# A change to a kernel

A Trainium2 kernel in raw Bass. Each change is traced through the code before it is run; then its result is given, and at the end why.

## The inputs

From the reference program:

~~~python
D_MODEL = 2048
BATCH = 1
SEQ = 256
DEPTH = 1
EPS = 1e-6
NSA_HEAD_DIM = 128
NSA_HEADS = D_MODEL // 256
NSA_KV_GROUPS = 2
NSA_HPG = NSA_HEADS // NSA_KV_GROUPS
NSA_WIDTH = NSA_HEADS * NSA_HEAD_DIM
NSA_KV_WIDTH = NSA_KV_GROUPS * NSA_HEAD_DIM
CMP_BLOCK = 32
CMP_STRIDE = 16
SLC_BLOCK = 64
SLC_TOPK = 16
WINDOW = 512
Q_BLOCK = 128
SEL_BIG = 1e6
RWKV_HEAD_DIM = 64
RWKV_HEADS = D_MODEL // 128
RWKV_WIDTH = RWKV_HEADS * RWKV_HEAD_DIM
W_RANK = 64
A_RANK = 64
G_RANK = 160
LNX_EPS = 64e-5
NSA_COLS = NSA_WIDTH + 6 * NSA_KV_WIDTH + 3 * NSA_HEADS
RWKV_COLS = 3 * RWKV_WIDTH + W_RANK + A_RANK + G_RANK
IN_COLS = NSA_COLS + RWKV_COLS
MIX_WIDTH = NSA_WIDTH + RWKV_WIDTH
MEM_TOKENS = 256
MEM_HEADS = 4
MEM_HEAD_DIM = D_MODEL // MEM_HEADS
N_GROUPS = 4
EXPERTS_PER_GROUP = 8
N_EXPERTS = N_GROUPS * EXPERTS_PER_GROUP
TOP_K_INNER = 2
EXPERT_FF = 256
kernel_name = "hymba_nsa_rwkv7_hiermoe_layer"
~~~

The reference program's inputs, by name, type and shape:

~~~text
x: float32 [1, 256, 2048]
mem: float32 [1, 256, 2048]
ln1_g: float32 [1, 2048]
w_in: float32 [1, 2048, 5944]
cmp_pos_k: float32 [1, 32, 128]
cmp_w1_k: float32 [1, 4096, 128]
cmp_w2_k: float32 [1, 128, 128]
cmp_pos_v: float32 [1, 32, 128]
cmp_w1_v: float32 [1, 4096, 128]
cmp_w2_v: float32 [1, 128, 128]
nsa_norm_g: float32 [1, 1024]
rwkv_mu: float32 [1, 3360]
rwkv_w0: float32 [1, 1024]
rwkv_w_up: float32 [1, 64, 1024]
rwkv_a0: float32 [1, 1024]
rwkv_a_up: float32 [1, 64, 1024]
rwkv_g_up: float32 [1, 160, 1024]
rwkv_k_k: float32 [1, 1024]
rwkv_k_a: float32 [1, 1024]
rwkv_r_k: float32 [1, 16, 64]
rwkv_lnx_g: float32 [1, 1024]
rwkv_lnx_b: float32 [1, 1024]
w_out: float32 [1, 2048, 2048]
ln_mem_g: float32 [1, 2048]
ln2_g: float32 [1, 2048]
wq_mem: float32 [1, 2048, 2048]
wk_mem: float32 [1, 2048, 2048]
wv_mem: float32 [1, 2048, 2048]
wo_mem: float32 [1, 2048, 2048]
ln3_g: float32 [1, 2048]
router_group_w: float32 [1, 2048, 4]
router_group_b: float32 [1, 4]
router_expert_w: float32 [1, 2048, 32]
router_expert_b: float32 [1, 32]
moe_w_gate: float32 [1, 32, 2048, 256]
moe_w_up: float32 [1, 32, 2048, 256]
moe_w_down: float32 [1, 32, 256, 2048]
lnf_g: float32 [2048]
~~~

## The kernel

This version passes the check below. Parts that the changes do not touch are left out, as marked.

~~~python
from contextlib import ExitStack
import concourse.bass as bass
from concourse import mybir
F32 = mybir.dt.float32
F32R = mybir.dt.float32r
I32 = mybir.dt.int32
ALU = mybir.AluOpType
ACT = mybir.ActivationFunctionType
AX = mybir.AxisListType
P = 128
T, D = 256, 2048
NT = T // P
NC = D // P
# ... lines 14 to 16 left out
CMP, STRIDE = 32, 16
NCMP = (T - CMP) // STRIDE + 1
KAPPA = 0.6065306597126334
# ... lines 20 to 25 stand in the diff
MH, MHD = 4, 512
NGR, EPG, NE, FF = 4, 8, 32, 256
CAP = P
UC = 256
RING = 4
# ... lines 31 to 38 left out
    def at(self, key):
        return self.sem, self.value[key]
    def mark(self, key):
        assert self.steps[self.n] == key, (self.steps[self.n], key)
        self.n += 1
        return self.sem, 1
def decoder_layer(nc, x_in, mem, ln1_g, w_in, cmp_pos_k, cmp_w1_k, cmp_w2_k, cmp_pos_v, cmp_w1_v,
# ... lines 46 to 50 left out
    with ctx:
        def sem(name):
            return ctx.enter_context(nc.semaphore(name))
        ARENA = 52992
        FIXED = 25280
        arenas = [ctx.enter_context(nc.sbuf_tensor("arena_fixed", [P, FIXED], F32)),
                  ctx.enter_context(nc.sbuf_tensor("arena_phases", [P, ARENA - FIXED], F32))]
# ... lines 58 to 64 left out
            def take(self, *dims):
                n = 1
                for d in dims:
                    n *= d
                assert self.at + n <= self.end, (self.at, n, self.end)
                k = int(self.at >= FIXED)
                assert k or self.at + n <= FIXED
                v = arenas[k][:, self.at - k * FIXED:self.at + n - k * FIXED]
                self.at += n
                if len(dims) == 1:
                    return v
                names = "abcde"[:len(dims)]
                kw = {c: d for c, d in zip(names[1:], dims[1:])}
                return v.rearrange(f"p ({' '.join(names)}) -> p {' '.join(names)}", **kw)
        UN = NC * UC
        fixed = Region(0, FIXED)
        ring = fixed.take(RING, UN)
        hT_at = fixed.at
        hT = fixed.take(NC, T)
        concat_at = fixed.at
        concatT = fixed.take(NC, T)
        ident = fixed.take(P)
# ... lines 87 to 93 stand in the diff
        maskc = fixed.take(2, 16)
        biasc = fixed.take(2, 16)
# ... lines 96 to 98 left out
        r1 = Region(start, ARENA)
        qT = r1.take(NH, T)
        kvc = r1.take(4, T)
# ... lines 102 to 110 stand in the diff
        wad = r1.take(2, T)
        gds = r1.take(2, T)
# ... lines 113 to 134 stand in the diff
        keep2 = r2.at
        biasw = r2.take(2, T)
# ... lines 137 to 172 left out
        r5.at = -(-r5.at // 8) * 8
# ... lines 174 to 181 left out
        G = take_over("gather_onehots", NT, P)
# ... lines 183 to 225 left out
        bank = [ctx.enter_context(nc.psum_tensor(f"bank{i}", [P, 512], F32)) for i in range(8)]
        def b2(i, n=2):
            return bank[i][:, :].rearrange("p (a b) -> p a b", a=n)
# ... lines 229 to 236 left out
        def rkv(g):
            for j in range(3):
                units.append((("rkv", g, j), win, R0 + j * RW + g * UC))
        rkv(0)
# ... lines 241 to 243 left out
        nsa_col.update({("kc", 0): 1024, ("vc", 0): 1280, ("ks", 0): 1536, ("vs", 0): 1792,
                        ("kw", 0): 2048, ("vw", 0): 2304})
# ... lines 246 to 255 stand in the diff
        units.append(("mem", "mem", 0))
        wkm = wk_mem[0].rearrange("(c p) n -> p c n", p=P)
# ... lines 258 to 285 left out
        dve_self, act_self, pool_self = sem("dve_self"), sem("act_self"), sem("pool_self")
# ... lines 287 to 299 left out
        pool_c = Progress(sem("pool_constants"), ["clear", "ident", "masks", "nsa", "moe"])
        pe_c = Progress(sem("pe_params"), ["prm"])
        dve_c = Progress(sem("dve_params"), ["prm", "mixm", "gds"])
        act_c = Progress(sem("act_params"), ["tm"])
# ... lines 304 to 329 stand in the diff
        dve_n = Progress(sem("dve_norm"), [k for n in NORMS for k in
                                           [(n, "var"), (n, "xn")] + [(n, "out", f) for f in range(fills[n])]]
# ... lines 332 to 342 left out
        act_a = Progress(sem("act_nsa"), ["hc", "th"] + [
# ... lines 344 to 376 left out
        def freed(u):
# ... lines 378 to 380 left out
            if key == "mem":
                return pe_n.at(("nm", 7))
# ... lines 383 to 389 stand in the diff
        def flat(ap):
            return ap.rearrange("p a b -> p (a b)")
        block = ctx.enter_context(nc.Block())
        @block.sync
        def _(sp):
            def load(u):
# ... lines 396 to 401 left out
                dst = unit_kc(s)
                if key in ("x", "mem"):
                    src = (x_in if key == "x" else mem)[0].rearrange("(t p) d -> p t d", p=P)
                    dst = slot(s).rearrange("p (t d) -> p t d", t=NT)
                elif key in ("w1k", "w1v"):
                    w1 = (cmp_w1_k if key == "w1k" else cmp_w1_v)[0]
                    src = w1.rearrange("(l d) f -> d l f", d=HD)
                    dst = slot(s).rearrange("p (l f) -> p l f", l=CMP)
                elif key == "misc":
                    sp.dma_start(dst[:, :, P:2 * P], win[:, :, R0 + 3 * RW:R0 + 3 * RW + P]).then_inc(s_gl[0], 16)
                    src, dst = win[:, :, R0 + 3 * RW + P:R0 + 3 * RW + 2 * P], dst[:, :, 0:P]
                elif key == "misc2":
                    sp.dma_start(dst[:, :, 0:24], win[:, :, 2560:2584]).then_inc(s_gl[1], 16)
                    src, dst = win[:, :, R0 + 3 * RW + 256:R0 + 3 * RW + 288], dst[:, :, 32:64]
                else:
                    src = wcols(src, c0)
                sp.dma_start(dst, src).then_inc(ring_full[s], 16)
# ... lines 419 to 423 left out
            for w, r, n in rows:
                src = (rwkv_r_k[0].rearrange("(a b) d -> a (b d)", b=2) if w is None
                       else w[0].rearrange("(a b) -> a b", b=P))
                sp.dma_start(tA[r:r + n, 0, 0:P], src).then_inc(s_prm, 16)
# ... lines 428 to 432 left out
            sp.dma_start(tB[28:60, 0, 0:P], cmp_pos_k[0]).then_inc(s_prm, 16)
            sp.dma_start(tB[60:92, 0, 0:P], cmp_pos_v[0]).then_inc(s_prm, 16)
# ... lines 435 to 527 left out
        def _(pe):
            def project(u, m):
                key = units[u][0]
                b, s, half, c = bank[order[u] % 2], u % RING, m // NC, m % NC
# ... lines 532 to 576 left out
            pe.wait_ge(*pool_c.at("ident"))
            pe.transpose(bank[2][:, 0:P], tA[:, 0, 0:P], ident)
            pe.transpose(bank[2][:, P:2 * P], tB[:, 0, 0:P], ident).then_inc(*pe_c.mark("prm"))
            norm_transposes("n1", x_slot, 8)
            pe.wait_ge(*dve_n.at(("n1", "out", 7)))
            for u in range(1, fill_of[0][0]):
                for m in range(2 * NC):
# ... lines 584 to 601 stand in the diff
                              start=True, stop=True)
                for pi in range(2):
                    mm = pe.matmul(bank[3][:, pi * T:pi * T + T], aup[0:64, pi * P:pi * P + P], wad[0:64, 1, :],
                                   start=True, stop=True)
                mm.then_inc(*pe_rw.mark(("wa", g)))
                gap()
                pe.wait_ge(*dve_rw.at(("kx2", g)))
                pe.matmul(bank[4][:, :], bd64, tG.rearrange("p a b -> p (a b)"), start=True, stop=True)\
# ... lines 610 to 706 stand in the diff
                pe.matmul(bank[6][:, :], bd64, tA.rearrange("p a b -> p (a b)"), start=True, stop=True)\
                  .then_inc(*pe_rw.mark(("mean", g)))
                gap()
# ... lines 710 to 720 stand in the diff
            pe.wait_ge(*pool_a.at("blk"))
            for i, key in enumerate(("w1k", "w1v")):
# ... lines 723 to 972 left out
        def _(act):
# ... lines 974 to 983 left out
            def copy_out(u):
# ... lines 985 to 995 left out
                elif key[0] == "rkv":
                    act.wait_ge(*(dve_rw.at(("mix", key[1] - 1)) if key[1] else dve_c.at("mixm")))
                    ins = nc.scalar.copy(zraw[:, 2 * key[2]:2 * key[2] + 2, 1:T + 1], b2(i))
                else:
                    j = key[1]
                    if key[0] == "mv":
                        dst = vm[:, :, j * UC:j * UC + UC]
                    elif key[0] in ("vs", "vw"):
                        dst = vsw[:, ("vs", "vw").index(key[0])]
                    else:
                        into, at = {"q": (qT, 2 * j), "mk": (kmT, 2 * j), "kc": (kvc, 0), "vc": (kvc, 2),
                                    "ks": (ksw, 0), "kw": (ksw, 2)}[key[0]]
                        dst = into[:, at:at + 2, :]
# ... lines 1009 to 1012 left out
            act.wait_ge(*pool_c.at("masks"))
# ... lines 1014 to 1018 left out
            A(gds[:, 0, :], z[:, 0, :], ACT.Tanh, scale=0.5)
            A(gds[0:32, 1, :], z[0:32, 3, :], ACT.Tanh, scale=0.5).then_inc(*act_c.mark("tm"))
            for u in first[2:]:
# ... lines 1022 to 1034 stand in the diff
                    ins = A(tB[:, pi, :], b2(3)[:, pi, :], ACT.Tanh, bias=prm2[:, ca:ca + 1], scale=0.5)
                ins.then_inc(*act_rw.mark(("th", g)))
                gap()
                act.wait_ge(*dve_rw.at(("D", g)))
                A(flat(tE), flat(tD), ACT.Exp, scale=-KAPPA)
                A(flat(tH), flat(tD), ACT.Exp, scale=KAPPA)
                A(flat(tA), flat(tA), ACT.Exp, scale=-KAPPA)
                A(em, tC.rearrange("p a (c t) -> p a c t", t=CH)[:, :, :, CH // 2 - 1], ACT.Exp, scale=-KAPPA)\
                    .then_inc(*act_rw.mark(("exp", g)))
                act.wait_ge(*dve_rw.at(("ssm", g)))
# ... lines 1045 to 1073 stand in the diff
                A(flat(tG), flat(tG), ACT.Sqrt).then_inc(*act_rw.mark(("sq2", g)))
                gap(32 * len(fl))
            act.wait_ge(*dve_rw.at(("out", NGRP - 1)))
            act.wait_ge(*full(index["mem"]))
            sumsq("nm", mem_slot, D, flat(kmT)[:, 0:D])
# ... lines 1079 to 1083 left out
            A(hc3[:, :, 0:2 * NCMP], hc2[:, :, 0:2 * NCMP], ACT.Tanh, scale=0.7978845608028654)\
                .then_inc(*act_a.mark("th"))
# ... lines 1086 to 1091 left out
            for i in range(NHT + 2):
# ... lines 1093 to 1105 left out
                if 0 < i <= NHT:
# ... lines 1107 to 1113 left out
                    nc.scalar.copy(t_[0:NCMP, 4, :], bank[6][0:NCMP, 0:P]).then_inc(*act_a.mark(("t", i - 1)))
                    gap2(FILL2)
                if i > 1:
                    h, tt = HT[i - 2]
                    act.wait_ge(*pe_a.at(("o", i - 2)))
                    nc.scalar.copy(ya[:, tt, h * P:h * P + P], bank[7][:, 0:P]).then_inc(*act_a.mark(("o", i - 2)))
# ... lines 1120 to 1249 left out
        def _(dve):
# ... lines 1251 to 1305 left out
            shift_mix([z[0:32, 3, :]], 3, 1, 32, c_mu + 27, tC).then_inc(*dve_c.mark("mixm"))
            dve.wait_ge(*act_c.at("tm"))
            V.tensor_scalar(gds[0:32, 1, :], gds[0:32, 1, :], 0.5, 0.5, ALU.mult, ALU.add)
            V.tensor_scalar(gds[:, 0, :], gds[:, 0, :], 0.5, 0.5, ALU.mult, ALU.add).then_inc(*dve_c.mark("gds"))
            dve.wait_ge(*pool_c.at("masks"))
            for g in range(NGRP):
                for j in range(3):
                    dve.wait_ge(*act_proj.at(index[("rkv", g, j)]))
# ... lines 1314 to 1316 left out
                ins.then_inc(*dve_rw.mark(("mix", g)))
                dve.wait_ge(*dve_rw.at(("mix", g)))
                zr, zk, zv = z[:, 0:2, :], z[:, 2:4, :], z[:, 4:6, :]
# ... lines 1320 to 1322 left out
                V.tensor_tensor(tG, tF, tF, ALU.mult).then_inc(*dve_rw.mark(("kx2", g)))
                dve.wait_ge(*act_rw.at(("th", g)))
# ... lines 1325 to 1332 left out
                V.tensor_tensor(tA, tD, tA, ALU.subtract).then_inc(*dve_rw.mark(("D", g)))
                dve.wait_ge(*pe_rw.at(("ss", g)))
                V.tensor_scalar(flat(tG), bank[4][:, :], 1e-24, None, ALU.max).then_inc(*dve_rw.mark(("ssm", g)))
                dve.wait_ge(*act_rw.at(("sq1", g)))
                link(V.reciprocal(flat(tG), flat(tG)))
                link(V.tensor_tensor(tF, tF, tG, ALU.mult))
                for pi in range(2):
                    ins = V.tensor_scalar(tG[:, pi, :], tB[:, pi, :], col(c_ka + 2 * g + pi),
                                          prm2[:, 16 + 2 * g + pi:17 + 2 * g + pi], ALU.mult, ALU.add)
                link(ins)
                link(V.tensor_tensor(tG, tG, zk, ALU.mult))
                for pi in range(2):
# ... lines 1345 to 1378 stand in the diff
                        if lv > 1:
# ... lines 1380 to 1408 stand in the diff
                link(V.tensor_tensor(tB, tB, tG, ALU.mult))
                for pi in range(2):
                    ins = V.tensor_scalar(tB[:, pi, :], tB[:, pi, :], col(c_lg + 2 * g + pi), col(c_lb + 2 * g + pi),
# ... lines 1412 to 1418 stand in the diff
            hcv, hc2v, hc3v = (t[:, :, 0:2 * NCMP] for t in (hc, hc2, hc3))
            dve.wait_ge(*act_a.at("hc"))
# ... lines 1421 to 1424 left out
            dve.wait_ge(*act_a.at("th"))
# ... lines 1426 to 1429 left out
            V.tensor_copy(flat(vcmp)[0:NCMP], bank[5][0:NCMP, 0:2 * P]).then_inc(*dve_a.mark("kcmp"))
# ... lines 1431 to 1689 left out
            norm("nf", x, x, D, gain=lnf).then_inc(*dve_n.mark(("nf", "out")))
        @block.gpsimd
        def _(pool):
            link = Chain(pool, pool_self)
            G_ = nc.gpsimd
            def select(ap, op, base, pattern, ch, fill=0.0):
                return G_.affine_select(out=ap, in_=ap, compare_op=op, fill=fill, base=base, pattern=pattern,
                                        channel_multiplier=ch)
            G_.memset(tA[:, 0, 0:P], 0.0)
            G_.memset(tB[:, 0, 0:P], 0.0).then_inc(*pool_c.mark("clear"))
# ... lines 1700 to 1731 stand in the diff
                link(G_.memset(biasc[:, tt, :], 0.0))
# ... lines 1733 to 1749 stand in the diff
                for g in range(NG):
                    kv = kvc[:, 2 * i + g, :].rearrange("p (m r) -> p m r", r=STRIDE)
                    for lh in range(2):
                        o = blk[:, i, lh * 16:lh * 16 + 16, g * NCMP:g * NCMP + NCMP].rearrange("p l c -> p c l")
                        c0 = (c_posk, c_posv)[i] + lh * 16
                        ins = G_.tensor_tensor(o, kv[:, lh:lh + NCMP, :], bc(prm[:, c0:c0 + 16].unsqueeze(1), NCMP, 16),
# ... lines 1756 to 1760 left out
            G_.tensor_copy(biasw[:, 0, 0:1], biasw[:, 0, 0:1]).then_inc(*pool_c.mark("nsa"))
# ... lines 1762 to 1771 left out
            select(strictU, ALU.is_gt, 0, [[1, P]], -1).then_inc(*pool_c.mark("moe"))
# ... lines 1773 to 1775 left out
            def onehots(n):
                if n is None:
                    G_.tensor_copy(ccol, comb[:, :, 0:EPG])
                    G_.tensor_copy(pcol, posm[:, :, 0:1]).then_inc(pool_mc, 1)
                    pool.wait_ge(pool_mc, 1)
                else:
# ... lines 1782 to 1784 left out
                    G_.tensor_copy(pcol, posm[:, :, bass.ds(n, 1)]).then_inc(pool_mc, 1)
# ... lines 1786 to 1819 left out
~~~

## The check

Each version is built for the chip and then run in the instruction-level simulator with its race detector on. The run must end, and the outputs must be finite and agree with the reference within bounds. A version can fail by a data race, a semaphore race, a deadlock, NaN or inf, wrong values, a read of memory that it has not written, or a refusal by the build. The simulator fills memory that was never written with NaN and refuses most reads of bytes that still belong to an earlier tile.

## Change 1, to the kernel above

~~~diff
--- before.py
+++ after.py
@@ -20,6 +20,7 @@
 LNX_EPS = 64e-5
 CH = 64
 NCH = T // CH
+HEADS = (slice(0, CH), slice(CH, 2 * CH))
 NGRP = 4
 NSA_COLS = 2584
 RW = 1024
@@ -87,7 +88,6 @@
         bd64 = fixed.take(P)
         prm = fixed.take(2 * P)
         prm2 = fixed.take(25)
-        hm = fixed.take(4)
         rms_s = fixed.take(2)
         rms_r = fixed.take(2)
         gates = fixed.take(2, 24)
@@ -102,9 +102,9 @@
         ksw = r1.take(4, T)
         vsw = r1.take(2, NT, 256)
         nsa_end = r1.at
-        M2 = r1.take(2, P)
-        MTk = r1.take(6, P)
-        M0 = r1.take(P)
+        masks = r1.take(9, CH)
+        M2, MTk, M0 = masks[:, 0:2], masks[:, 2:8], masks[:, 8]
+        id64 = r1.take(CH)
         reset = r1.take(T)
         zraw = r1.take(6, T + 1)
         z = r1.take(6, T)
@@ -113,22 +113,23 @@
         wup = r1.take(256)
         aup = r1.take(256)
         gup = r1.take(2, 256)
-        tA, tB, tC, tD, tE, tF, tG, tH, tI = (r1.take(2, T) for _ in range(9))
+        temps = r1.take(9, 2, T)
+        tA, tB, tC, tD, tE, tF, tG, tH, tI = (temps[:, i] for i in range(9))
+        wide = temps[:, 3:6].rearrange("p a b c -> p (a b c)")[:, 0:9 * P].rearrange("p (k n) -> p k n", n=P)
         fac = r1.take(2, 4)
         em = r1.take(2, 4)
-        CR = r1.take(2, 2, 2, T)
+        CR = r1.take(2, 2, T)
         BK = r1.take(2, 2, T)
-        BKt = r1.take(2, 2, 2, P)
-        Vh = r1.take(2, 2, 2, P)
-        AK = r1.take(2, 4, 2, P)
-        AB = r1.take(2, 4, 2, P)
-        XI = concatT[:, 0:4, :].rearrange("p (a b) (c d) -> p a (b c) d", a=2, c=2)
-        XT = concatT[:, 4:8, :].rearrange("p (a b) (c d) -> p a (b c) d", a=2, c=2)
-        AM = r1.take(2, 4, P)
-        Ps = BK.rearrange("p a b (c d) -> p a (b c) d", c=2)
+        BKt = r1.take(NCH, 2, 2, CH)
+        Vt = r1.take(NCH, 2, CH)
+        AK = r1.take(2, 4, 2, CH)
+        AB = r1.take(2, 4, 2, CH)
+        X = r1.take(2, 2, 4, CH)
+        AM = r1.take(2, 4, CH)
+        Ps = r1.take(2, 4, CH)
         S = r1.take(2, 2, CH)
-        Zs = r1.take(4, CH)
-        Us = r1.take(4, CH)
+        Zs = r1.take(2, CH)
+        Us = r1.take(2, CH)
         r2 = Region(nsa_end, ARENA)
         kmT = r2.take(NC, T)
         vm = r2.take(NT, D)
@@ -246,10 +247,10 @@
         fill_of = []
         for g in range(NGRP):
             first = len(units)
+            if g + 1 < NGRP:
+                rkv(g + 1)
             for key in nsa_order[g]:
                 units.append((key, win, nsa_col[key]))
-            if g + 1 < NGRP:
-                rkv(g + 1)
             fill_of.append(list(range(first, len(units))))
         units.append(("w1k", "w1", 0))
         units.append(("w1v", "w1", 1))
@@ -304,26 +305,30 @@
         LV = range(1, 6)
         pe_rw = Progress(sem("pe_rwkv"), [
             k for g in range(NGRP) for k in
-            [("wa", g), ("ss", g), ("bon", g), ("tr", g), ("G", g, 0), ("G", g, 1)]
-            + [k for lv in LV for k in [("P", g, lv, 0), ("P", g, lv, 1), ("X", g, lv, 0), ("X", g, lv, 1)]]
-            + [k for c in range(NCH) for k in [("Z", g, c), ("U", g, c), ("Y", g, c)]]
+            [("wa", g), ("ss", g), ("bon", g), ("G", g, 0), ("G", g, 1), ("AK", g)]
+            + [k for lv in LV for k in [("P", g, lv, 0), ("P", g, lv, 1), ("X", g, lv, 0), ("X", g, lv, 1)]
+               + {1: [("trb", g)], 2: [("trv", g)]}.get(lv, [])]
+            + [k for c in range(NCH) for k in
+               [("Z", g, c), ("U", g, c)] + ([("S", g, c)] if c < NCH - 1 else []) + [("Y", g, c)]]
             + [("mean", g), ("g", g)]])
         act_rw = Progress(sem("act_rwkv"), [
             k for g in range(NGRP) for k in
-            [("th", g), ("exp", g), ("sq1", g), ("trb", g)]
-            + [("Ps", g, lv, tt) for lv in LV for tt in range(2)]
+            [("th", g), ("exp", g), ("sq1", g)]
+            + [k for lv in LV for k in [("Ps", g, lv, 0), ("Ps", g, lv, 1)]
+               + {1: [("trb", g)], 2: [("trv", g)]}.get(lv, [])]
             + [("Zs", g, c) for c in range(NCH)] + [("ys", g), ("sq2", g)]])
         dve_rw = Progress(sem("dve_rwkv"), [
             k for g in range(NGRP) for k in
-            [("mix", g), ("kx2", g), ("D", g), ("ssm", g), ("bon", g), ("hat", g), ("Vh", g), ("G", g, 0),
-             ("G", g, 1)]
+            [("mix", g), ("kx2", g), ("D", g), ("ssm", g), ("bon", g), ("hat", g), ("tI", g), ("G", g, 0),
+             ("G", g, 1), ("AK", g)]
             + [("X", g, lv, tt) for lv in LV for tt in range(2)]
             + [k for c in range(NCH) for k in
                ([("Us", g, c), ("S", g, c)] if c < NCH - 1 else [("Us", g, c)])]
             + [("yc", g), ("ve", g), ("out", g)]])
         pool_rw = Progress(sem("pool_rwkv"), [
             k for g in range(NGRP) for k in
-            [("X0", g, 0), ("X0", g, 1)] + [("AM", g, lv, tt) for lv in LV for tt in range(2)]])
+            [("X0", g, 0), ("AM", g, 1, 0), ("X0", g, 1), ("AM", g, 1, 1)]
+            + [("AM", g, lv, tt) for lv in LV if lv > 1 for tt in range(2)]])
         NORMS = ("n1", "nm", "na", "n2", "n3")
         fills = {k: (4 if k == "na" else 8) for k in NORMS}
         act_n = Progress(sem("act_norm"), [k for n in NORMS + ("nf",) for k in [(n, "sq"), (n, "sqrt")]])
@@ -383,7 +388,7 @@
             if key in ("w1k", "w1v"):
                 return pe_a.at("h")
             return pe_proj.at(u)
-        FILLS = [26, 4, 4, 4, 3, 3] + [2] * 20 + [2] * 12 + [4]
+        FILLS = [12, 28, 8, 5] + [1] * 20 + [2] * 12 + [5]
         FILL2 = 11
         def bc(ap, *shape):
             return ap.broadcast_to([ap.shape[0], *shape])
@@ -584,18 +589,16 @@
                     project(u, m)
             for g in range(NGRP):
                 fl = fill_of[g]
-                cur, at = [0], iter(FILLS)
+                cur, fills_at = [0], iter(FILLS)
                 def gap(n=None):
-                    n = next(at) if n is None else n
+                    n = next(fills_at) if n is None else n
                     for _ in range(n):
                         if cur[0] < 32 * len(fl):
                             u, m = fl[cur[0] // 32], cur[0] % 32
                             project(u, m)
                             cur[0] += 1
                 pe.wait_ge(s_up, 64 * (g + 1))
-                if g:
-                    pe.wait_ge(*dve_rw.at(("out", g - 1)))
-                else:
+                if g == 0:
                     pe.wait_ge(*act_c.at("tm"))
                 for pi in range(2):
                     pe.matmul(bank[2][:, pi * T:pi * T + T], wup[0:64, pi * P:pi * P + P], wad[0:64, 0, :],
@@ -610,97 +613,124 @@
                   .then_inc(*pe_rw.mark(("ss", g)))
                 gap()
                 pe.wait_ge(*dve_rw.at(("bon", g)))
-                pe.matmul(bank[5][:, :], bd64, tD.rearrange("p a b -> p (a b)"), start=True, stop=True)\
+                pe.matmul(bank[6][:, :], bd64, tD.rearrange("p a b -> p (a b)"), start=True, stop=True)\
                   .then_inc(*pe_rw.mark(("bon", g)))
                 gap()
+                def chunk(c):
+                    return slice(c * CH, c * CH + CH)
+                def pairs(tt):
+                    return [(k, 2 * tt + k // 2, k % 2) for k in range(4)]
                 pe.wait_ge(*dve_rw.at(("hat", g)))
                 for tt in range(NT):
-                    for pi in range(2):
-                        for j in range(2):
-                            pe.transpose(bank[6 + tt][:, (2 * pi + j) * P:(2 * pi + j) * P + P],
-                                         BK[:, j, pi, tt * P:tt * P + P], ident)
+                    for k, c, pi in pairs(tt):
+                        for r in HEADS:
+                            pe.matmul(b2(2 + 2 * tt, 4)[r, k, :].rearrange("p (a b) -> p a b", a=2),
+                                      BK[r, 0, pi, chunk(c)], CR[r, pi, :, chunk(c)], start=True, stop=True)
+                    for k, c, pi in pairs(tt):
+                        for r in HEADS:
+                            mm = pe.matmul(bank[5 + 2 * tt][r, k * CH:k * CH + CH], CR[r, pi, 0, chunk(c)],
+                                           BK[r, 0, pi, chunk(c)], start=True, stop=True)
+                    mm.then_inc(*pe_rw.mark(("G", g, tt)))
+                pe.wait_ge(*dve_rw.at(("tI", g)))
                 for tt in range(NT):
-                    for pi in range(2):
-                        mm = pe.transpose(bank[2][:, (2 * tt + pi) * P:(2 * tt + pi) * P + P],
-                                          z[:, 4 + pi, tt * P:tt * P + P], ident)
-                mm.then_inc(*pe_rw.mark(("tr", g)))
+                    for k, c, pi in pairs(tt):
+                        for r in HEADS:
+                            mm = pe.matmul(b2(3 + 3 * tt, 4)[r, k, :].rearrange("p (a b) -> p a b", a=2),
+                                           BK[r, 1, pi, chunk(c)], CR[r, pi, :, chunk(c)], start=True, stop=True)
+                mm.then_inc(*pe_rw.mark(("AK", g)))
                 gap()
-                for tt in range(NT):
-                    if tt == 0:
-                        pe.wait_ge(*dve_rw.at(("Vh", g)))
-                        pe.wait_ge(*act_rw.at(("trb", g)))
-                    else:
-                        pe.wait_ge(*dve_rw.at(("G", g, 0)))
-                    for j in range(2):
-                        for h in range(4):
-                            pi, q = divmod(h, 2)
-                            mm = pe.matmul(b2(2 + 2 * (1 - j) + pi)[:, q, :].rearrange("p (a b) -> p a b", a=2),
-                                           BK[:, j, pi, tt * P:tt * P + P], CR[:, pi, q, :, tt * P:tt * P + P],
-                                           start=True, stop=True)
-                    for h in range(4):
-                        pi, q = divmod(h, 2)
-                        mm = pe.matmul(bank[6][:, h * P:h * P + P], CR[:, pi, q, 0, tt * P:tt * P + P],
-                                       BK[:, 0, pi, tt * P:tt * P + P], start=True, stop=True)
-                    mm.then_inc(*pe_rw.mark(("G", g, tt)))
-                    gap()
                 for lv in LV:
                     for tt in range(NT):
                         pe.wait_ge(*pool_rw.at(("AM", g, lv, tt)))
                         if lv == 1:
-                            pe.wait_ge(*pool_rw.at(("X0", g, tt)))
-                            pe.wait_ge(*dve_rw.at(("G", g, 1)))
+                            pe.wait_ge(*dve_rw.at(("G", g, tt)))
                         else:
                             pe.wait_ge(*dve_rw.at(("X", g, lv - 1, tt)))
-                        for h in range(4):
-                            mm = pe.matmul(bank[2 + tt][:, h * P:h * P + P], AM[:, tt, h, :], XI[:, tt, h, :],
-                                           start=True, stop=True)
+                        for k in range(4):
+                            for r in HEADS:
+                                mm = pe.matmul(bank[2 + 2 * tt][r, k * CH:k * CH + CH], AM[r, tt, k, :],
+                                               X[r, tt, 0, k, :], start=True, stop=True)
                         mm.then_inc(*pe_rw.mark(("P", g, lv, tt)))
                         gap()
                     for tt in range(NT):
                         pe.wait_ge(*act_rw.at(("Ps", g, lv, tt)))
-                        for h in range(4):
+                        o = b2(5 + 2 * tt, 2)
+                        for k in range(4):
                             if lv < 5:
-                                pe.matmul(bank[4 + tt][:, h * P:h * P + P], XT[:, tt, h, :], Ps[:, tt, h, :],
-                                          start=True, stop=True)
-                            mm = pe.matmul(bank[6 + tt][:, h * P:h * P + P], Ps[:, tt, h, :], XT[:, tt, h, :],
-                                           start=True, stop=True)
+                                for r in HEADS:
+                                    pe.matmul(o[r, 0, k * CH:k * CH + CH], X[r, tt, 1, k, :], Ps[r, tt, k, :],
+                                              start=True, stop=True)
+                            for r in HEADS:
+                                mm = pe.matmul(o[r, 1, k * CH:k * CH + CH], Ps[r, tt, k, :], X[r, tt, 1, k, :],
+                                               start=True, stop=True)
                         mm.then_inc(*pe_rw.mark(("X", g, lv, tt)))
                         gap()
+                    if lv == 1:
+                        pe.wait_ge(*dve_rw.at(("AK", g)))
+                        for tt in range(NT):
+                            for k, c, pi in pairs(tt):
+                                for j in range(2):
+                                    for r in HEADS:
+                                        at = (2 * k + j) * CH
+                                        mm = pe.matmul(bank[3 + 3 * tt][r, at:at + CH], BK[r, j, pi, chunk(c)],
+                                                       ident[r, r], start=True, stop=True)
+                        mm.then_inc(*pe_rw.mark(("trb", g)))
+                    if lv == 2:
+                        pe.wait_ge(*act_rw.at(("trb", g)))
+                        for c in range(NCH):
+                            for pi in range(2):
+                                for r in HEADS:
+                                    at = (2 * c + pi) * CH
+                                    mm = pe.matmul(bank[3][r, at:at + CH], z[r, 4 + pi, chunk(c)], ident[r, r],
+                                               start=True, stop=True)
+                        mm.then_inc(*pe_rw.mark(("trv", g)))
                 for c in range(NCH):
-                    tt, half = divmod(c, 2)
+                    tt, c2 = divmod(c, 2)
                     Sc = S[:, c % 2]
-                    pe.wait_ge(*(dve_rw.at(("S", g, c - 1)) if c else dve_rw.at(("X", g, 5, 1))))
-                    for h in range(4):
-                        pi, q = divmod(h, 2)
-                        o = bank[2][:, h * CH:h * CH + CH]
+                    if c:
+                        pe.wait_ge(*dve_rw.at(("S", g, c - 1)))
+                    else:
+                        pe.wait_ge(*dve_rw.at(("X", g, 5, 1)))
+                        pe.wait_ge(*act_rw.at(("trv", g)))
+                    for pi in range(2):
                         if c:
-                            pe.matmul(o, CR[:, pi, q, 0, tt * P:tt * P + P], Sc[:, pi, :], start=True, stop=False)
-                        mm = pe.matmul(o, AK[:, tt, h, 0, :], Vh[:, half, tt, pi, q * CH:q * CH + CH],
-                                       start=c == 0, stop=True)
+                            for r in HEADS:
+                                pe.matmul(bank[2][r, pi * CH:pi * CH + CH], CR[r, pi, 0, chunk(c)], Sc[r, pi, :],
+                                          start=True, stop=False)
+                        for r in HEADS:
+                            mm = pe.matmul(bank[2][r, pi * CH:pi * CH + CH], AK[r, tt, 2 * c2 + pi, 0, :],
+                                           Vt[r, c, pi, :], start=c == 0, stop=True)
                     mm.then_inc(*pe_rw.mark(("Z", g, c)))
                     gap()
                     pe.wait_ge(*act_rw.at(("Zs", g, c)))
-                    for h in range(4):
-                        mm = pe.matmul(bank[3][:, h * CH:h * CH + CH], XT[:, tt, h, :], Zs[:, h, :],
-                                       start=True, stop=True)
+                    for pi in range(2):
+                        for r in HEADS:
+                            mm = pe.matmul(bank[3][r, pi * CH:pi * CH + CH], X[r, tt, 1, 2 * c2 + pi, :], Zs[r, pi, :],
+                                           start=True, stop=True)
                     mm.then_inc(*pe_rw.mark(("U", g, c)))
                     gap()
                     pe.wait_ge(*dve_rw.at(("Us", g, c)))
                     if c < NCH - 1:
-                        for h in range(4):
-                            pi, q = divmod(h, 2)
-                            o = bank[4][q * CH:q * CH + CH, pi * CH:pi * CH + CH]
-                            pe.matmul(o, BKt[:, tt, pi, 0, q * CH:q * CH + CH], Us[:, h, :], start=True, stop=False)
-                            pe.matmul(o, BKt[:, tt, pi, 1, q * CH:q * CH + CH],
-                                      Vh[:, half, tt, pi, q * CH:q * CH + CH], start=False, stop=True)
-                    for h in range(4):
-                        pi, q = divmod(h, 2)
-                        o = bank[5][q * CH:q * CH + CH, pi * T + c * CH:pi * T + c * CH + CH]
-                        pe.matmul(o, Us[:, h, :], AB[:, tt, h, 1, half * CH:half * CH + CH], start=True, stop=False)
+                        for pi in range(2):
+                            for r in HEADS:
+                                pe.matmul(bank[4][r, pi * CH:pi * CH + CH], BKt[r, c, pi, 0, :], Us[r, pi, :],
+                                          start=True, stop=False)
+                            for r in HEADS:
+                                mm = pe.matmul(bank[4][r, pi * CH:pi * CH + CH], BKt[r, c, pi, 1, :], Vt[r, c, pi, :],
+                                               start=False, stop=True)
+                        mm.then_inc(*pe_rw.mark(("S", g, c)))
+                    for pi in range(2):
+                        at = pi * T + c * CH
+                        for r in HEADS:
+                            pe.matmul(bank[7][r, at:at + CH], Us[r, pi, :], AB[r, tt, 2 * c2 + pi, 1, :],
+                                      start=True, stop=False)
                         if c:
-                            pe.matmul(o, Sc[:, pi, :], CR[:, pi, q, 1, c * CH:c * CH + CH], start=False, stop=False)
-                        mm = pe.matmul(o, Vh[:, half, tt, pi, q * CH:q * CH + CH],
-                                       AK[:, tt, h, 1, half * CH:half * CH + CH], start=False, stop=True)
+                            for r in HEADS:
+                                pe.matmul(bank[7][r, at:at + CH], Sc[r, pi, :], CR[r, pi, 1, chunk(c)],
+                                          start=False, stop=False)
+                        for r in HEADS:
+                            mm = pe.matmul(bank[7][r, at:at + CH], Vt[r, c, pi, :], AK[r, tt, 2 * c2 + pi, 1, :],
+                                           start=False, stop=True)
                     mm.then_inc(*pe_rw.mark(("Y", g, c)))
                     gap()
                 pe.wait_ge(*act_rw.at(("ys", g)))
@@ -710,11 +740,11 @@
                 pe.wait_ge(*dve_rw.at(("yc", g)))
                 if g == 0:
                     pe.wait_ge(*dve_c.at("gds"))
-                pe.matmul(bank[7][:, :], bd64, tC.rearrange("p a b -> p (a b)"), start=True, stop=True)
+                pe.matmul(bank[4][:, :], bd64, tC.rearrange("p a b -> p (a b)"), start=True, stop=True)
                 for pi in range(2):
-                    pe.matmul(bank[3][:, pi * T:pi * T + T], gup[:, 0, pi * P:pi * P + P], gds[:, 0, :],
+                    pe.matmul(bank[5][:, pi * T:pi * T + T], gup[:, 0, pi * P:pi * P + P], gds[:, 0, :],
                               start=True, stop=False)
-                    mm = pe.matmul(bank[3][:, pi * T:pi * T + T], gup[0:32, 1, pi * P:pi * P + P], gds[0:32, 1, :],
+                    mm = pe.matmul(bank[5][:, pi * T:pi * T + T], gup[0:32, 1, pi * P:pi * P + P], gds[0:32, 1, :],
                                    start=False, stop=True)
                 mm.then_inc(*pe_rw.mark(("g", g)))
                 gap(32 * len(fl))
@@ -1022,13 +1052,15 @@
                 copy_out(u)
             for g in range(NGRP):
                 fl = fill_of[g]
-                cur, at = [0], iter(FILLS)
+                cur, fills_at = [0], iter(FILLS)
                 def gap(n=None):
-                    n = next(at) if n is None else n
+                    n = next(fills_at) if n is None else n
                     old, cur[0] = cur[0], min(cur[0] + n, 32 * len(fl))
                     for j in range(old // 32, cur[0] // 32):
                         copy_out(fl[j])
                 act.wait_ge(*pe_rw.at(("wa", g)))
+                if g:
+                    act.wait_ge(*dve_rw.at(("out", g - 1)))
                 for pi in range(2):
                     cw, ca = 2 * g + pi, 8 + 2 * g + pi
                     A(tA[:, pi, :], b2(2)[:, pi, :], ACT.Tanh, bias=prm2[:, cw:cw + 1], scale=0.5)
@@ -1045,29 +1077,34 @@
                 A(flat(tG), flat(tG), ACT.Sqrt).then_inc(*act_rw.mark(("sq1", g)))
                 gap()
                 gap()
-                act.wait_ge(*pe_rw.at(("tr", g)))
-                for tt in range(NT):
-                    ins = nc.scalar.copy(BKt[:, tt].rearrange("p a b c -> p (a b c)"), bank[6 + tt][:, :])
-                ins.then_inc(*act_rw.mark(("trb", g)))
-                gap()
-                gap()
                 gap()
                 for lv in LV:
                     for tt in range(NT):
                         act.wait_ge(*pe_rw.at(("P", g, lv, tt)))
-                        nc.scalar.copy(flat(Ps[:, tt]), bank[2 + tt][:, :]).then_inc(*act_rw.mark(("Ps", g, lv, tt)))
+                        nc.scalar.copy(Ps[:, tt].rearrange("p a b -> p (a b)"), bank[2 + 2 * tt][:, 0:T])\
+                            .then_inc(*act_rw.mark(("Ps", g, lv, tt)))
                         gap()
+                    if lv == 1:
+                        act.wait_ge(*pe_rw.at(("trb", g)))
+                        for tt in range(NT):
+                            ins = nc.scalar.copy(BKt[:, 2 * tt:2 * tt + 2].rearrange("p a b c d -> p (a b c d)"),
+                                                 bank[3 + 3 * tt][:, :])
+                        ins.then_inc(*act_rw.mark(("trb", g)))
+                    if lv == 2:
+                        act.wait_ge(*pe_rw.at(("trv", g)))
+                        nc.scalar.copy(Vt.rearrange("p a b c -> p (a b c)"), bank[3][:, :])\
+                            .then_inc(*act_rw.mark(("trv", g)))
                     gap()
                     gap()
                 for c in range(NCH):
                     act.wait_ge(*pe_rw.at(("Z", g, c)))
-                    nc.scalar.copy(flat(Zs), bank[2][:, 0:T]).then_inc(*act_rw.mark(("Zs", g, c)))
+                    nc.scalar.copy(flat(Zs), bank[2][:, 0:P]).then_inc(*act_rw.mark(("Zs", g, c)))
                     gap()
                     gap()
                     if c < NCH - 1:
                         gap()
                 act.wait_ge(*pe_rw.at(("Y", g, NCH - 1)))
-                nc.scalar.copy(flat(tA), bank[5][:, :]).then_inc(*act_rw.mark(("ys", g)))
+                nc.scalar.copy(flat(tA), bank[7][:, :]).then_inc(*act_rw.mark(("ys", g)))
                 gap()
                 gap()
                 act.wait_ge(*dve_rw.at(("ve", g)))
@@ -1345,34 +1382,28 @@
                     ins = V.scalar_tensor_tensor(out=tD[:, pi, :], in0=zr[:, pi, :], scalar=col(c_rk + 2 * g + pi),
                                                  in1=tG[:, pi, :], op0=ALU.mult, op1=ALU.mult)
                 ins.then_inc(*dve_rw.mark(("bon", g)))
-                for q in range(2):
-                    V.scalar_tensor_tensor(out=CR[:, :, q, 0, :], in0=tF, scalar=hm[:, 2 + q:3 + q], in1=tA,
-                                           op0=ALU.mult, op1=ALU.mult)
-                    V.scalar_tensor_tensor(out=CR[:, :, q, 1, :], in0=zr, scalar=hm[:, q:q + 1], in1=tE,
-                                           op0=ALU.mult, op1=ALU.mult)
+                V.scalar_tensor_tensor(out=CR[:, :, 0, :], in0=tF, scalar=-1.0, in1=tA, op0=ALU.mult, op1=ALU.mult)
+                V.tensor_tensor(CR[:, :, 1, :], zr, tE, ALU.mult)
                 link(V.tensor_tensor(tB, tF, tB, ALU.mult))
                 V.tensor_tensor(BK[:, 0], tB, tH, ALU.mult)
                 V.tensor_tensor(BK[:, 1], tG, tH, ALU.mult)
                 V.tensor_tensor(fac[:, :, 0:NCH - 1], tE.rearrange("p a (c t) -> p a c t", t=CH)[:, :, 0:NCH - 1, CH - 1],
                                 em[:, :, 1:NCH], ALU.mult).then_inc(*dve_rw.mark(("hat", g)))
                 dve.wait_ge(*pe_rw.at(("bon", g)))
-                V.tensor_tensor(tI, b2(5), zv, ALU.mult)
-                dve.wait_ge(*pe_rw.at(("tr", g)))
-                for half in range(2):
-                    ins = V.tensor_scalar(Vh[:, half].rearrange("p a b c -> p (a b c)"), bank[2][:, :],
-                                          hm[:, half:half + 1], None, ALU.mult)
-                ins.then_inc(*dve_rw.mark(("Vh", g)))
-                m2_ = bc(flat(M2).unsqueeze(1), 2, 2 * P)
+                V.tensor_tensor(tI, b2(6), zv, ALU.mult).then_inc(*dve_rw.mark(("tI", g)))
+                m2_ = bc(flat(M2).unsqueeze(1), 4, P)
+                def masked(dst, b):
+                    return V.tensor_tensor(dst.rearrange("p a b c -> p a (b c)"), b2(b, 4), m2_, ALU.mult)
                 for tt in range(NT):
                     dve.wait_ge(*pe_rw.at(("G", g, tt)))
-                    for pi in range(2):
-                        for dst, b in ((AK, 2 + pi), (AB, 4 + pi)):
-                            V.tensor_tensor(dst[:, tt, 2 * pi:2 * pi + 2].rearrange("p a b c -> p a (b c)"), b2(b),
-                                            m2_, ALU.mult)
-                    link(V.tensor_tensor(XI[:, tt], b2(6, 4), bc(M0.unsqueeze(1), 4, P), ALU.mult))
-                    V.tensor_tensor(XI[:, tt], XI[:, tt], bc(ident.unsqueeze(1), 4, P), ALU.add)\
+                    masked(AB[:, tt], 2 + 2 * tt)
+                    link(V.tensor_tensor(X[:, tt, 0], b2(5 + 2 * tt, 8)[:, 0:4, :], bc(M0.unsqueeze(1), 4, CH), ALU.mult))
+                    V.tensor_tensor(X[:, tt, 0], X[:, tt, 0], bc(id64.unsqueeze(1), 4, CH), ALU.add)\
                         .then_inc(*dve_rw.mark(("G", g, tt)))
-                dve.wait_ge(*dve_rw.at(("G", g, 1)))
+                dve.wait_ge(*pe_rw.at(("AK", g)))
+                masked(AK[:, 0], 3)
+                masked(AK[:, 1], 6).then_inc(*dve_rw.mark(("AK", g)))
+                dve.wait_ge(*dve_rw.at(("AK", g)))
                 for lv in LV:
                     for tt in range(NT):
                         dve.wait_ge(*pe_rw.at(("X", g, lv, tt)))
@@ -1380,29 +1411,30 @@
                             dve.wait_ge(*dve_rw.at(("X", g, lv - 1, tt)))
                         else:
                             dve.wait_ge(*pool_rw.at(("X0", g, tt)))
+                        o = X[:, tt].rearrange("p a b c -> p a (b c)")
                         if lv < 5:
-                            V.tensor_tensor(XI[:, tt], XI[:, tt], b2(4 + tt, 4), ALU.add)
-                        V.tensor_tensor(XT[:, tt], XT[:, tt], b2(6 + tt, 4), ALU.add)\
-                            .then_inc(*dve_rw.mark(("X", g, lv, tt)))
+                            ins = V.tensor_tensor(o, o, b2(5 + 2 * tt), ALU.add)
+                        else:
+                            ins = V.tensor_tensor(o[:, 1], o[:, 1], b2(5 + 2 * tt)[:, 1], ALU.add)
+                        ins.then_inc(*dve_rw.mark(("X", g, lv, tt)))
                 for c in range(NCH):
                     dve.wait_ge(*pe_rw.at(("U", g, c)))
-                    V.tensor_scalar(flat(Us), bank[3][:, 0:T], hm[:, c % 2:c % 2 + 1], None, ALU.mult)\
-                        .then_inc(*dve_rw.mark(("Us", g, c)))
+                    V.tensor_copy(flat(Us), bank[3][:, 0:P]).then_inc(*dve_rw.mark(("Us", g, c)))
                     if c < NCH - 1:
-                        dve.wait_ge(*pe_rw.at(("Y", g, c)))
+                        dve.wait_ge(*pe_rw.at(("S", g, c)))
                         Pc = bank[4][:, 0:2 * CH].rearrange("p (a b) -> p a b", a=2)
                         f_ = bc(fac[:, :, c:c + 1], 2, CH)
                         if c:
                             dve.wait_ge(*dve_rw.at(("S", g, c - 1)))
-                            link(V.tensor_tensor(S[:, c % 2], S[:, c % 2], Pc, ALU.add))
-                        V.tensor_tensor(S[:, (c + 1) % 2], S[:, c % 2] if c else Pc, f_, ALU.mult)\
+                            link(V.tensor_tensor(S[:, (c + 1) % 2], S[:, c % 2], Pc, ALU.add))
+                        V.tensor_tensor(S[:, (c + 1) % 2], S[:, (c + 1) % 2] if c else Pc, f_, ALU.mult)\
                             .then_inc(*dve_rw.mark(("S", g, c)))
                 dve.wait_ge(*pe_rw.at(("mean", g)))
                 link(V.scalar_tensor_tensor(out=flat(tB), in0=bank[6][:, :], scalar=-1.0 / CH, in1=flat(tA),
                                             op0=ALU.mult, op1=ALU.add))
                 V.tensor_tensor(tC, tB, tB, ALU.mult).then_inc(*dve_rw.mark(("yc", g)))
                 dve.wait_ge(*pe_rw.at(("g", g)))
-                V.tensor_scalar(flat(tG), bank[7][:, :], 1.0 / CH, LNX_EPS, ALU.mult, ALU.add)\
+                V.tensor_scalar(flat(tG), bank[4][:, :], 1.0 / CH, LNX_EPS, ALU.mult, ALU.add)\
                     .then_inc(*dve_rw.mark(("ve", g)))
                 dve.wait_ge(*act_rw.at(("sq2", g)))
                 link(V.reciprocal(flat(tG), flat(tG)))
@@ -1412,7 +1444,7 @@
                                           ALU.mult, ALU.add)
                 link(ins)
                 link(V.tensor_tensor(tB, tB, tI, ALU.add))
-                V.tensor_tensor(concatT[:, 8 + 2 * g:10 + 2 * g, :], tB, b2(3), ALU.mult)\
+                V.tensor_tensor(concatT[:, 8 + 2 * g:10 + 2 * g, :], tB, b2(5), ALU.mult)\
                     .then_inc(*dve_rw.mark(("out", g)))
             norm("nm", mem_slot, mem_slot, D).then_inc(*dve_n.mark(("nm", "xn")))
             dve.wait_ge(*act_proj.at(last_in))
@@ -1700,32 +1732,31 @@
             link(G_.memset(ident, 0.0))
             link(select(ident, ALU.not_equal, 0, [[-1, P]], 1, fill=1.0))
             G_.memset(zraw, 0.0).then_inc(*pool_c.mark("ident"))
+            strict, prev, lower = wide[:, 0:2], wide[:, 2:8], wide[:, 8]
             bds = {}
             for k, B in enumerate((2, 4, 8, 16, 32, 64)):
-                m = bd64 if B == CH else MTk[:, k, :]
+                m = bd64 if B == CH else prev[:, k, :]
                 link(G_.memset(m, 1.0))
                 v = m.rearrange("p (n b) -> p n b", b=B)
                 link(select(v, ALU.is_ge, 0, [[-B, P // B], [0, B]], 1))
                 link(select(v, ALU.is_ge, B - 1, [[B, P // B], [0, B]], -1))
                 bds[B] = m
             for j in range(2):
-                link(G_.tensor_copy(M2[:, j, :], bd64))
-                link(select(M2[:, j, :], ALU.is_gt if j == 0 else ALU.is_ge, 0, [[1, P]], -1))
-            link(G_.tensor_copy(M0, bds[2]))
-            link(select(M0, ALU.is_gt, 0, [[-1, P]], 1))
-            link(G_.tensor_copy(MTk[:, 5, :], bd64))
+                link(G_.tensor_copy(strict[:, j, :], bd64))
+                link(select(strict[:, j, :], ALU.is_gt if j == 0 else ALU.is_ge, 0, [[1, P]], -1))
+            link(G_.tensor_copy(lower, bds[2]))
+            link(select(lower, ALU.is_gt, 0, [[-1, P]], 1))
+            link(G_.tensor_copy(prev[:, 5, :], bd64))
             for k in range(5, 0, -1):
-                link(G_.tensor_tensor(MTk[:, k, :], MTk[:, k, :], MTk[:, k - 1, :], ALU.subtract))
+                link(G_.tensor_tensor(prev[:, k, :], prev[:, k, :], prev[:, k - 1, :], ALU.subtract))
             for k in range(6):
-                link(select(MTk[:, k, :], ALU.is_gt, 0, [[1, P]], -1))
+                link(select(prev[:, k, :], ALU.is_gt, 0, [[1, P]], -1))
+            for r in HEADS:
+                G_.tensor_copy(masks[r], wide[r, :, r])
+                link(G_.tensor_copy(id64[r], ident[r, r]))
             link(G_.memset(reset, 1.0))
             rv = reset.rearrange("p (c t) -> p c t", t=CH)
             link(select(rv, ALU.not_equal, 0, [[0, NCH], [1, CH]], 0))
-            for j in range(2):
-                v = hm[:, 2 * j:2 * j + 2]
-                link(G_.memset(v, 1.0 - 2 * j))
-                link(select(hm[:, 2 * j:2 * j + 1], ALU.is_ge, CH - 1, [[0, 1]], -1))
-                link(select(hm[:, 2 * j + 1:2 * j + 2], ALU.is_ge, -CH, [[0, 1]], 1))
             for tt in range(NT):
                 link(G_.memset(maskc[:, tt, :], 1.0))
                 link(select(maskc[:, tt, :], ALU.is_ge, tt * P - CMP + 1, [[-STRIDE, 16]], 1))
@@ -1733,17 +1764,18 @@
                 link(select(biasc[:, tt, :], ALU.is_ge, tt * P - CMP + 1, [[-STRIDE, 16]], 1, fill=BIG))
             G_.tensor_copy(maskc[:, 0, 15:16], maskc[:, 0, 15:16]).then_inc(*pool_c.mark("masks"))
             for g in range(NGRP):
+                def level(lv, tt):
+                    return G_.tensor_tensor(AM[:, tt], AB[:, tt, :, 0, :], bc(MTk[:, lv, :].unsqueeze(1), 4, CH), ALU.mult)
                 for tt in range(NT):
                     pool.wait_ge(*dve_rw.at(("G", g, tt)))
-                    link(G_.tensor_tensor(XT[:, tt], AB[:, tt, :, 0, :], bc(MTk[:, 0, :].unsqueeze(1), 4, P), ALU.mult))
-                    G_.tensor_tensor(XT[:, tt], XT[:, tt], bc(ident.unsqueeze(1), 4, P), ALU.add)\
+                    link(G_.tensor_tensor(X[:, tt, 1], AB[:, tt, :, 0, :], bc(MTk[:, 0, :].unsqueeze(1), 4, CH), ALU.mult))
+                    G_.tensor_tensor(X[:, tt, 1], X[:, tt, 1], bc(id64.unsqueeze(1), 4, CH), ALU.add)\
                         .then_inc(*pool_rw.mark(("X0", g, tt)))
-                for lv in LV:
+                    level(1, tt).then_inc(*pool_rw.mark(("AM", g, 1, tt)))
+                for lv in LV[1:]:
                     for tt in range(NT):
-                        if lv > 1:
-                            pool.wait_ge(*pe_rw.at(("P", g, lv - 1, tt)))
-                        G_.tensor_tensor(AM[:, tt], AB[:, tt, :, 0, :], bc(MTk[:, lv, :].unsqueeze(1), 4, P), ALU.mult)\
-                            .then_inc(*pool_rw.mark(("AM", g, lv, tt)))
+                        pool.wait_ge(*pe_rw.at(("P", g, lv - 1, tt)))
+                        level(lv, tt).then_inc(*pool_rw.mark(("AM", g, lv, tt)))
             pool.wait_ge(*dve_rw.at(("out", NGRP - 1)))
             pool.wait_ge(*act_proj.at(last_in))
             for i in range(2):
~~~

### Trace

1. The hunks in order.
- `HEADS`: two partition slices, 0:64 and 64:128.
- Fixed region: `hm` removed (4 floats).
- r1: `masks` [9,64] and `id64` replace the 128-wide masks; `temps` holds tA..tI, with `wide` over tD..tF; CR, BKt, AK, AB, AM, Zs, Us are reshaped or halved; Vt replaces Vh; X replaces XI/XT in concatT; Ps gets its own bytes.
- Units: `rkv(g+1)` moves ahead of the nsa units.
- Progress lists: pe, act, dve and pool rwkv.
- `FILLS`: 37 entries.
- PE: the `out` wait is dropped, per-head 64x64 matmuls, banks 2 to 7 reassigned.
- ACT: an `out` wait is added; trb and trv copies move into levels 1 and 2.
- DVE: CR without `hm`, masks, X updates, S update, banks 4 and 5 at the end.
- Pool: masks built in `wide`, then copied; level 1 fused with X0.

2. Space and shapes. Masks go from 1152 to 640 floats; CR, AK and AB each lose 1024; Vh to Vt, AM lose 512 each; X and Ps add 1536. r1 shrinks. `wide` uses 9*128 = 1152 of the 3*2*256 = 1536 floats in `temps[:, 3:6]`. This closes.

3. Progress order. PE marks G0, G1, AK, then P,P,X,X per level with trb after level 1 and trv after level 2, then Z,U,S,Y (no S at c=3), mean, g. The list has the same sequence. ACT: Ps0, Ps1, trb at level 1; trv at level 2; matches. DVE: tI, G0, G1, AK; matches. Pool: X0 0, AM 1 0, X0 1, AM 1 1, then levels 2 to 5; matches. No assertion in `mark` fires.

4. Gap counts. PE calls `gap()` after wa, ss, bon, AK (4), 4 per level (20), 3 per chunk (12), and after mean (1): 37. FILLS has 4+20+12+1 = 37. ACT: one after th, three after sq1, 4 per level, 2 or 3 per chunk (11), two after ys: 37. Neither iterator runs out.

5. Can ACT stall PE at the moved copies? ACT waits for `trb` before its two X-gap copies of level 1, while PE projects in those gaps first. Cumulative steps: 53 before the levels, 55 after the P gaps, 57 after the X gaps. Unit 1 ends at 64, so no unit boundary lies there. Level 2's X gaps end at 61, again before 64. PE therefore needs no copy that ACT holds back, on the two-bank rotation `bank[order[u] % 2]`. Earlier, unit 0 ends in the 28-gap; ACT copies it after sq1, which depends on PE's ss, already issued before that gap. No cycle.

6. The moved rkv units. `copy_out` for ("rkv", g+1, j) waits `mix` of g. The first such copy comes after cumulative 32, past th and D of group g, so mix g is already done. DVE mix g+1 follows out g on DVE's own queue, and the units have all been copied by `gap(32 * len(fl))`. z is therefore not replaced while PE's trv reads it. For g=3 no rkv is added and the last unit is unchanged.

7. The dropped PE wait on `out`. For g>=1, wa writes banks 2 and 3. Last reader of bank 2 is ACT's Zs at c=3, and of bank 3 DVE's Us at c=3; PE waited for both before U and Y. Bank 5, which `out` reads, is next written by G after `hat`, and DVE marks hat after out g-1. Bank 4, read at `ve`, is next written by ss after `kx2`, also later on DVE. What protects tA and tB? ACT writes them at th, and `act.wait_ge(*dve_rw.at(("out", g - 1)))` now stands before. Closed.

8. Banks from G to AK. G writes 2 and 5 (tt=0), 4 and 7 (tt=1). Bank 2 was read at th (before D, hence before hat), 4 at ssm, 7 at ys of g-1, for which PE waited. AK writes 3 and 6; bank 6 held bon, read into tI, and PE waits `("tI", g)`. Bank 3 was read at th. DVE reads 2,5 while PE fills 4,7, then 3,6: disjoint.

9. Levels. P writes 2+2tt after `dve G tt`, which covers DVE's reads of that bank and of 5+2tt. Does X at level 1 see X[:, tt, 1]? The explicit X0 wait is gone, but pool's AM(1,tt) mark follows X0(tt) on the same counter, and the X0 add carries its own increment, so the value needs both. Closed. X(lv) needs Ps(lv), which needs P(lv), which waited for X(lv-1,tt): bank 5+2tt has been read. DVE overwrites X only after pe X(lv,tt); `b2(5+2*tt)` gives 2x256 columns, the same layout as o[:,0] and o[:,1]. At level 5 only half 1 is written by PE and only that is read.
AM for lv>1 waits P(lv-1,tt), so PE has finished with it. Pool's first AM of the next group comes after G there, which follows all of PE's earlier work.

10. trb and trv. trb writes 3 and 6 after dve AK; columns (2k+j)*64 with k = 2*(c%2)+pi match BKt[c,pi,j]. trv rewrites 3 after act trb; columns (2c+pi)*64 match Vt. `ident[r, r]` is the identity in both diagonal blocks. BK survives since Ps no longer aliases it. PE waits trv before Z(0), which also covers BKt. Bank 6 is next written at mean, bank 3 at U(0), after ACT's reads.

11. Chunks. Z contracts source time through AK with Vt and, for c>0, CR with Sc; shapes are 64x64 per head on equal partitions. Start flags: per pi, start for both heads, then continue. The Trainium skill says `first_mm` clears bits over the bank on the quadrants written; the heads use different quadrants (0,1 against 2,3), and pi=0 is complete before pi=1 starts. In bank 7 each (pi, c) region also closes before the next opens, and clearing bits keeps data.
The heads use different row tiles into one bank, possibly at once. The PSUM page quotes a caution on row tiles sharing a bank, but its measured collision is same bank and same quadrant, with different quadrants clean for different engines. Every row tile here writes its own two quadrants, never shared, so the measured fault does not arise.

12. State update. DVE now waits S(c) rather than Y(c), while Y(c) still reads S[c%2]. Does DVE overwrite it? Its two ops now both write `S[:, (c + 1) % 2]`, with a `link` between. The earlier PE readers of that slot are Z and Y of an earlier chunk, which precede S(c) on PE; the Trainium skill states matmuls complete in program order. Bank 4 is rewritten by S(c+1) only after Us(c+1), later on DVE than the reads. Us(c+1) waits U(c+1), after Y(c). Closed.

13. End of group. Bank 4 takes the variance after `yc`, bank 5 the gate; DVE's last reads were Pc at c=2 and X level 5. The reads now name 4 and 5 in `ve` and `out`. CR with scalar -1.0 equals the old hm columns 2 and 3 without the head masking, which the partition slices replace.

14. Masks. `wide[r, :, r]` is [64,9,64], matching `masks[r]`; block patterns repeat in both diagonal blocks. Selects are linked before the copies, and "masks" is marked later. ACT and DVE wait "masks" before the group loop, hence before tD..tF are used there. The visible earlier DVE temporary is tC; lines 1251 to 1305 are left out, so another use of tD..tF there cannot be excluded. Printed loads touch only tA and tB.

15. Every printed hazard has an ordering. The riskiest new access is DVE's early write of S during Y(c), closed by the `(c + 1) % 2` slot. Residual doubt lies in unseen users of `wide`'s bytes. The forecast is a pass.

Verdict before the run: it passes the check (chance of passing: 84 in 100).

### Result

The version passed the check. It also gave the right result on a Trainium2 chip.

## Why change 1 passed

A near version failed with a data race:

~~~text
RaceCondition: Single-core race (core 0)
WRITE(arena_phases) without proper synchronization with prior op READ(arena_phases) which is PE instruction #682, but this WRITE is only synchronized with PE instructions through #679.
Prior Instruction I-1209 :  PE Matmult out=[dt.float32@bank7_set+64:[[512, 64], [1, 64]]] in=[dt.float32@arena_phases_set+16086:[[27712, 64], [1, 64]], dt.float32@arena_phases_set+23574:[[27712, 64], [1, 64]]] start_tensor_calc=False stop_tensor_calc=False tile_size=(64, 64) tile_position=(0, 0) 
[cut]
~~~

From that version to this one:

~~~diff
--- before.py
+++ after.py
@@ -1427,6 +1427,6 @@
                         if c:
                             dve.wait_ge(*dve_rw.at(("S", g, c - 1)))
-                            link(V.tensor_tensor(S[:, c % 2], S[:, c % 2], Pc, ALU.add))
-                        V.tensor_tensor(S[:, (c + 1) % 2], S[:, c % 2] if c else Pc, f_, ALU.mult)\
+                            link(V.tensor_tensor(S[:, (c + 1) % 2], S[:, c % 2], Pc, ALU.add))
+                        V.tensor_tensor(S[:, (c + 1) % 2], S[:, (c + 1) % 2] if c else Pc, f_, ALU.mult)\
                             .then_inc(*dve_rw.mark(("S", g, c)))
                 dve.wait_ge(*pe_rw.at(("mean", g)))
~~~

The riskiest place is the state update. DVE used to wait `("Y", g, c)`; it now waits `pe_rw.at(("S", g, c))`, which PE marks before the Y matmuls that still read `Sc = S[:, c % 2]`. For c > 0 the passing lines write the sum and the scaled result to `S[:, (c + 1) % 2]` and only read `S[:, c % 2]`. The earlier PE readers of the written slot are Z and Y of an earlier chunk. They precede S(c) on PE, and the Trainium skill's TensorE page says matmuls complete in program order.

The near version put the sum back into `S[:, c % 2]`. Its message names the reader: PE #682, output at `bank7` +64, tile position (0, 0), neither starting nor stopping. That fits the matmul of `Sc[:, pi, :]` with `CR[r, pi, 1, chunk(c)]` at c=1, pi=0, first head. The write is synchronized only through #679, likely the last S(1) matmul: two `AB` matmuls separate it from #682. The message does not print the writing instruction; the differing lines make it likely the in-place add.

The deciding rule, that a write needs synchronization with an earlier read of the same bytes, comes from the message. The near version on a chip: not run.

The trace in hindsight. The forecast was right. Step 12 decided it: it asked whether DVE overwrites S during Y(c) and closed that with the `(c + 1) % 2` slot, which is the near version's fault. The recounts hold: 37 gaps on PE and on ACT, 53 fills before the levels, bank maps 2+2tt, 5+2tt and 3+3tt.

Step 14 left lines 1251 to 1305 open; the simulator pass, with its race detector, settles that doubt for the check. Step 11 read the row-tile caution through quadrants, an inference beyond the vendor's wording quoted on the PSUM page; the right result on the chip supports it for this kernel only.

To carry over. When a consumer's wait is moved from the end of a group of matmuls to an earlier mark, list the operands that the remaining matmuls still read and check that the consumer writes none of them in place.
